# A change to a kernel

A Trainium2 kernel in raw Bass. Each change is traced through the code before it is run; then its result is given, and at the end why.

## The inputs

From the reference program:

~~~python
D_MODEL = 1024
BATCH = 1
SEQ = 512
DEPTH = 1
DEC_BATCH = 8
DEC_SEQ = 1
PAST_LEN = 4096
PAGE_SIZE = 128
D_MIX = D_MODEL
D_SSM = D_MIX // 2
D_GMLP = D_MIX - D_SSM
SSM_GROUP = 16
N_SSM_GROUPS = D_SSM // SSM_GROUP
SSM_STATE = 64
CHUNK = 128
N_GMLP_HEADS = 4
GMLP_HEAD = D_GMLP // N_GMLP_HEADS
N_EXPERT_GROUPS = 4
EXPERTS_PER_GROUP = 8
N_EXPERTS = N_EXPERT_GROUPS * EXPERTS_PER_GROUP
TOP_K_INNER = 2
D_EXPERT = D_MODEL // 2
D_IN = 2 * D_SSM + 2 * D_GMLP
EPS = 1e-6
DT_MIN = 1e-3
DT_MAX = 1e-1
kernel_name = 'hymba_s5_gmlp_hmoe_step'
~~~

The reference program's inputs, by name, type and shape:

~~~text
x_prompt: float32 [1, 512, 1024]
x_sample: float32 [8, 1, 1024]
state_ssm_re: float32 [1, 8, 32, 64]
state_ssm_im: float32 [1, 8, 32, 64]
norm1_g: float32 [1, 1024]
w_in: float32 [1, 1024, 2048]
lam_re: float32 [1, 32, 64]
lam_im: float32 [1, 32, 64]
log_dt: float32 [1, 32]
ssm_b_re: float32 [1, 32, 64, 16]
ssm_b_im: float32 [1, 32, 64, 16]
ssm_c_re: float32 [1, 32, 16, 64]
ssm_c_im: float32 [1, 32, 16, 64]
ssm_d: float32 [1, 32, 16]
gmlp_norm_g: float32 [1, 4, 128]
gmlp_w_s: float32 [1, 4, 128, 128]
gmlp_b_s: float32 [1, 4, 128]
out_norm_ssm_g: float32 [1, 512]
out_norm_gmlp_g: float32 [1, 512]
w_out: float32 [1, 1024, 1024]
norm2_g: float32 [1, 1024]
w_router_group: float32 [1, 1024, 4]
b_router_group: float32 [1, 4]
w_router_expert: float32 [1, 1024, 32]
b_router_expert: float32 [1, 32]
w_gate: float32 [1, 32, 1024, 512]
w_up: float32 [1, 32, 1024, 512]
w_down: float32 [1, 32, 512, 1024]
final_norm_g: float32 [1024]
~~~

## The kernel

This version passes the check below. Parts that the changes do not touch are left out, as marked.

~~~python
import itertools
import math
from contextlib import ExitStack
import concourse.bass as bass
from concourse import mybir
D = 1024
DS = 512
NP_, NS = 512, 8
NTOK = NP_ + NS
NT = 5
ROWS = [128, 128, 128, 128, NS]
KD = D // 128
NQ, NST = 16, 128
T = 4
# ... lines 15 to 20 left out
NG, EPG, NE = 4, 8, 32
DE = 512
C = 64
NX = 2 * NTOK // C
NSLOT, UNIT = 9, 4096
# ... lines 26 to 36 left out
def build(nc, a, o):
    f32, i32, bf16 = mybir.dt.float32, mybir.dt.int32, mybir.dt.bfloat16
    ALU, ACT, AX = mybir.AluOpType, mybir.ActivationFunctionType, mybir.AxisListType
    ctx = ExitStack()
    with ctx:
        def sb(name, shape, dt=f32):
            return ctx.enter_context(nc.sbuf_tensor(name, shape, dt))
# ... lines 44 to 50 stand in the diff
        def cut(at, *shape):
            n = math.prod(shape)
            names = "abcde"[:len(shape)]
            return front_c[:, at:at + n].rearrange(f"p ({' '.join(names)}) -> p {' '.join(names)}",
                                                   **dict(zip(names, shape)))
        def at_word(at, *shape):
            n = math.prod(shape)
            v = mem[:, at:at + n]
            names = "abcde"[:len(shape)]
            if len(shape) == 1:
                return v
            return v.rearrange(f"p ({' '.join(names)}) -> p {' '.join(names)}",
                               **dict(zip(names, shape)))
        def view(at, *shape):
            return at_word(ARENA + at, *shape)
# ... lines 66 to 109 left out
        part = cut(2848, NS, NQ)
# ... lines 111 to 119 left out
        hn2T = view(8808, KD, 128)
        hn2 = view(9832, 2, D)
        x2 = view(12288, NT, D)
        gfb = view(18432, D)
        xg = view(19456, 2, D)
        xgT = view(21504, 2, KD, C)
        hT = view(22528, 2, 4, C)
# ... lines 127 to 133 stand in the diff
        fx = tiny[:, 66:71]
        epsc = tiny[:, 71:72]
        halfpi = tiny[:, 72:73]
        g2 = tiny[:, 84:92]
        st = sb("st", [128, 64])
        def early(at, *shape):
            return view(22368 + at, *shape)
        def small(at, *shape):
            return view(23808 + at, *shape)
        def as_bf16(v):
            return v.bitcast(bf16)
        LG = early(0, NT, 36)
        s4 = early(180, 3, NG)
        s32 = early(192, 5, NE)
# ... lines 148 to 155 stand in the diff
        cw = small(106, 2, NT)
        rs = small(116, 8, NT)
        m8 = small(156, NT, 8)
        rowid = small(196, NT, 2)
        vals = small(206, NT, 2, 2)
        Wp, Wq, Wr, Wm = (small(226 + 10 * k, NT, 2) for k in range(4))
        sv = small(266, 2, 2)
# ... lines 163 to 165 left out
        row_oh = as_bf16(small(376, NT * C)).rearrange("p (t j c) -> p t j c", t=NT, j=2)
        oh12 = small(696, NT, 2, NE)
        brb = small(336, 36)
        xxg = view(17408, D)
        xyst = xxg
        xhT = view(23040, 4, C)
        xxgT = view(23296, KD, C)
        xsg = view(23296, DE)
        xhh = xsg
        xprod = view(17408, 2 * NT, NE)
        xtile = view(17728, 3, 2 * NT)
        xoh = as_bf16(view(17760, NT * (NX + 1))).rearrange("p (k x) -> p k x", k=2 * NT)
        xentry = as_bf16(view(17856, 2 * NT * (NX + 1))).rearrange("p (k x w) -> p k x w", k=2 * NT, w=2)
        xrow = view(18048, 4, NE)
        vi = sb("vi", [128, C])
        iot = vi[:, :]
        ids = view(18176, 4, 2 * NE)[0:C]
        ohb = sb("ohb", [128, NT, 32], bf16)
        trib = sb("trib", [128, 128], bf16)
# ... lines 185 to 197 stand in the diff
        x_in = [sem(f"x_in{u}") for u in range(2)]
        w_full = [sem(f"w_full{s}") for s in range(NSLOT)]
        pk_in, b_in, mid_in = map(sem, "pk_in b_in mid_in".split())
        st_out = sem("st_out")
        consts, ws_masked = sem("consts"), sem("ws_masked")
        dve_step, act_step, pool_step = sem("dve_step"), sem("act_step"), sem("pool_step")
        ms_rdy, xg_rdy, dt_rdy, ang_rdy, trig_rdy, rms_rdy, diag_rdy, rs_ps, hn_rdy = map(
            sem, "ms_rdy xg_rdy dt_rdy ang_rdy trig_rdy rms_rdy diag_rdy rs_ps hn_rdy".split())
        vb_ps, vbp_ps, vb_ev, z4_rdy, vbs_sum = map(
            sem, "vb_ps vbp_ps vb_ev z4_rdy vbs_sum".split())
        ptst_rdy, qt_rdy, turn_rdy, rot_rdy = map(sem, "ptst_rdy qt_rdy turn_rdy rot_rdy".split())
        xa_ps, ua_copied, ub_copied, pt_ps, pt_copied, m_ps, m_copied, v_ps, v_used = map(
            sem, "xa_ps ua_copied ub_copied pt_ps pt_copied m_ps m_copied v_ps v_used".split())
        ga_ps, sig_ev, gr, vbn, dec_rdy, dec_used, h_rdy, h0_rdy, hout_rdy = map(
            sem, "ga_ps sig_ev gr vbn dec_rdy dec_used h_rdy h0_rdy hout_rdy".split())
        s_ps, s_ev, ub_ps, u_ev, yb_rdy, sqb_rdy, sumb_ps, rtb_rdy, mixb_rdy = map(
            sem, "s_ps s_ev ub_ps u_ev yb_rdy sqb_rdy sumb_ps rtb_rdy mixb_rdy".split())
        y_ps, y_ev, ya_rdy, sqa_rdy, suma_ps, rta_rdy, mixa_rdy = map(
            sem, "y_ps y_ev ya_rdy sqa_rdy suma_ps rta_rdy mixa_rdy".split())
        o_ps, o_ev, o_sc = sem("o_ps"), sem("o_ev"), sem("o_sc")
        n2sq, n2rt, hn2_rdy, rest_in, x2T_ps, x2T_ev, lg_ps, lg_ev, wr_rdy, rt_rdy = map(
            sem, "n2sq n2rt hn2_rdy rest_in x2T_ps x2T_ev lg_ps lg_ev wr_rdy rt_rdy".split())
        hn2_out = [sem(f"hn2_out{u}") for u in range(2)]
        ex_in, ex_out, oh_rdy, pre_ps, tot_ps, slot_rdy, tbl_ps, tbl_rdy = map(
            sem, "ex_in ex_out oh_rdy pre_ps tot_ps slot_rdy tbl_ps tbl_rdy".split())
        iota_rdy, vals_rdy, xslot_rdy, xtbl_ps, xtbl_rdy = map(
            sem, "iota_rdy vals_rdy xslot_rdy xtbl_ps xtbl_rdy".split())
        gu_used, gu_half, ig_rdy, is_rdy = map(sem, "gu_used gu_half ig_rdy is_rdy".split())
        xx_ig, xx_in, xx_T, xx_Tev, xx_gu, xx_sg, xx_h, xx_hT, xx_hTev, xx_dn, xx_y0, xx_y1, xx_out = map(
            sem, ("xx_ig xx_in xx_T xx_Tev xx_gu xx_sg xx_h xx_hT xx_hTev xx_dn xx_y0 xx_y1 xx_out").split())
        xg_in = [sem(f"xg_in{u}") for u in range(2)]
        y_out = [sem(f"y_out{u}") for u in range(2)]
# ... lines 230 to 245 stand in the diff
            return ring[:, s, :].rearrange("p (k n) -> p k n", k=KD)
        def as4(s):
            return ring[:, s, :].rearrange("p (k n) -> p k n", k=4)
        def by_pair(ps):
            return ps[:, :, :].rearrange("p a (b c) -> p (a b) c", c=256)
# ... lines 251 to 253 left out
        def u_copy(ql, e, half):
            ps = (psA, psB)[half]
            src = ps[32 * ql:32 * ql + 32, :, 0:256].rearrange("p (m h) (b j) -> p j m h b", h=2, j=T)[:, 3 - e]
            dst = U[32 * e:32 * e + 32, :, NS:NS + NB].rearrange("p (x l) (h b) -> p l x h b", l=4, h=2)[:, ql, 2 * half:2 * half + 2]
            return dst, src
        U_SAMPLE = {3: 0, 0: NS + NB}
        def u_sample(ql, e, half):
            at, ps = U_SAMPLE[e], (psA, psB)[half]
            src = ps[32 * ql:32 * ql + 32, :, 256:256 + NS].rearrange("p (m h) n -> p h m n", h=2)[:, 1]
            dst = U[32 * e:32 * e + 32, :, at:at + NS].rearrange("p (x l) n -> p l x n", l=4)[:, ql, 2 * half:2 * half + 2]
            return dst, src
        own = {0: psA[:, 2:4, :], 1: psB[:, 0:2, :], 2: psB[:, 2:4, :], 3: psA[:, 2:4, :], 4: psA[:, 0:2, :]}
        def stored(eng, n, u):
            if not isinstance(n, int) or n > 0:
                eng.wait_ge(y_out[u], n * 16)
        @block.sync
        def _(sp):
            def unit(s, src):
                sp.dma_start(src[0], src[1]).then_inc(w_full[s], 16)
# ... lines 273 to 275 left out
            for t in range(NT):
                sp.dma_start(x2[0:ROWS[t], t, :], xsrc(t)).then_inc(x_in[t // 3], 16)
# ... lines 278 to 281 left out
            unit(7, (ring[:, 7, :], a["w_ub"]))
            sp.wait_ge(ga_ps, 4)
            unit(6, (ring[:, 6, :], a["w_out"][1]))
            sp.wait_ge(vbn, NT)
            sp.dma_start(o[6].rearrange("o b l n -> (o b l) n"), vbs[0:NS]).then_inc(st_out, 16)
            sp.wait_ge(hout_rdy, 1)
# ... lines 288 to 300 stand in the diff
            sp.dma_start(brb[:, NG:], a["b_router_expert"].to_broadcast([128, NE])).then_inc(rest_in, 16)
            sp.wait_ge(mixb_rdy, 4)
            sp.dma_start(wr, a["w_router"]).then_inc(rest_in, 16)
            sp.wait_ge(y_ps, 4)
            for j in range(3):
                load(0, j)
# ... lines 307 to 351 stand in the diff
                sp.dma_start(dst, x2[0:ROWS[t], t, :]).then_inc(f_out, 16)
            sp.wait_ge(f_out, 16 * NT)
        @block.scalar
        def _(act):
            A = nc.scalar.activation
            steps = [0]
            def link(ins):
                steps[0] += 1
                ins.then_inc(act_step, 1)
                act.wait_ge(act_step, steps[0])
# ... lines 362 to 396 left out
            def squares(t):
                v = vb[:, t, :] if t < 4 else vbs[0:NS]
                for h in range(NH):
                    A(vsq[:, t, 128 * h:128 * h + 128] if t < 4 else vsq_s[h][0:NS], v[:, 128 * h:128 * h + 128], ACT.Square,
                      accum_out=st[0:ROWS[t], 24 + 4 * t + h:25 + 4 * t + h])
# ... lines 402 to 418 left out
            r0, r1 = (rot[:, r].rearrange("p q b -> p (q b)") for r in range(2))
# ... lines 420 to 451 left out
            for m in range(4):
# ... lines 453 to 455 left out
                A(uT[:, m, :].rearrange("p (a n) -> p a n", a=2), psA[:, 2 * (m % 2):2 * (m % 2) + 2, 0:HALF], ACT.Gelu).then_inc(u_ev, 1)
            for m in range(4):
                act.wait_ge(yb_rdy, m + 1)
                A(sT[:, m, :], uT[:, m, :], ACT.Square).then_inc(sqb_rdy, 1)
# ... lines 460 to 462 left out
                A(yg[:, ql], by_pair(psB)[:, 2 * bank:2 * bank + 4, 0:YC], ACT.Gelu).then_inc(y_ev, 1)
            def root_of_sums(ready):
# ... lines 465 to 471 stand in the diff
            for m in range(4):
                act.wait_ge(ya_rdy, m + 1)
                A(sigT[:, m, :], mixA[:, m, :], ACT.Square).then_inc(sqa_rdy, 1)
# ... lines 475 to 477 left out
            def square(n, t):
# ... lines 479 to 481 left out
                act.wait_ge(o_ev, n + 1)
                A(hn2[0:r, n % 2, :], x2[0:r, t, :], ACT.Square, accum_out=ss[0:r, 0, t:t + 1]).then_inc(n2sq, 1)
# ... lines 484 to 513 left out
            def further(x0, x1, other):
                with act.If(x0 < x1), act.Fori(x0, x1) as x:
                    act.wait_ge(xx_gu, x + 1)
                    A(xsg[64:128], other[0:64, 1, :], ACT.Silu).then_inc(xx_sg, 1)
                    act.wait_ge(xx_hT, x + 1)
                    A(xhT, other[:, 2, 0:256].rearrange("p (k c) -> p k c", k=4), ACT.Copy).then_inc(xx_hTev, 1)
                    act.wait_ge(xx_dn, x + 1)
                    A(xyst[0:C, 0:512], other[0:64, 0, :], ACT.Copy).then_inc(xx_y0, 1)
            def tile_step(s, i, u, last=False, before=True, own=False):
                ps, other = (psA, psB)[u], (psA, psB)[1 - u]
                act.wait_ge(gu_ps, s + 1)
                A(sg[64:128, u, :], ps[0:64, 1, :], ACT.Silu).then_inc(sg_rdy, 1)
                if before:
                    tail(s - 1, i, 1 - u)
                x0 = act.value_load(xb[0:1, bass.ds(s, 1)], min_val=0, max_val=NX)
                x1 = act.value_load(xb[0:1, bass.ds(s + 1, 1)], min_val=0, max_val=NX)
                further(x0, x1, other)
                if own:
                    tail(s, i, u)
            def tail(s, n_stored, u):
                ps = (psA, psB)[u]
# ... lines 535 to 546 left out
            x0 = act.value_load(xb[0:1, NE - 1:NE], min_val=0, max_val=NX)
            x1 = act.value_load(xb[0:1, NE:NE + 1], min_val=0, max_val=NX)
            further(x0, x1, psA)
            act.wait_ge(gu_ps, NE)
            A(sg[64:128, 1, :], psB[0:64, 1, :], ACT.Silu).then_inc(sg_rdy, 1)
            A(fx[:, 0:1], epsc[:, :], ACT.Sqrt)
            act.wait_ge(hT_ps, NE)
            A(hT[:, 1, :, :], psB[:, 2, 0:256].rearrange("p (k c) -> p k c", k=4), ACT.Copy).then_inc(hT_ev, 1)
            act.wait_ge(dn_ps, NE)
            act.wait_ge(picks_rdy, 1)
            A(ylast[:, 0:512], psB[0:64, 3, :], ACT.Copy).then_inc(y_last, 1)
            A(ylast[:, 512:1024], psB[64:128, 3, :], ACT.Copy).then_inc(y_last, 1)
# ... lines 559 to 565 stand in the diff
        def _(dve):
            V = nc.vector
            steps = [0]
            def link(ins):
                steps[0] += 1
                ins.then_inc(dve_step, 1)
                dve.wait_ge(dve_step, steps[0])
            def tt(out, x, y, op):
                return V.tensor_tensor(out, x, y, op)
# ... lines 575 to 802 left out
            def top_two(n, t):
# ... lines 804 to 816 left out
                mine, hit, count = (s32[0:r, k, :] for k in range(3))
# ... lines 818 to 826 left out
            def place(n, t):
                r = ROWS[t]
                dve.wait_ge(pre_ps, (2, 2, 4, 4, 5)[n])
                before = psA[0:r, 1, 32 * n:32 * n + NE].unsqueeze(1).to_broadcast([r, 2, NE])
# ... lines 831 to 865 left out
                    place(2, 1)
            top_two(4, 3)
# ... lines 868 to 881 stand in the diff
            tt(ex[:, :, 0:NG], LG[:, :, 0:NG], R(0).unsqueeze(2).to_broadcast([128, NT, NG]), ALU.subtract)
            tt(ex[:, :, NG], m8[:, :, 1], m8[:, :, 0], ALU.subtract).then_inc(ex_in, 1)
            W = lambda ap: ap.rearrange("p t j -> p (t j)")
            xt, xs, d, one = (xrow[:, m, :] for m in range(4))
            V.memset(xb[0:1, 0:1], 0)
            dve.wait_ge(tot_ps, 1)
            link(V.tensor_scalar(xt, psB[:, 2, 0:NE], 1.0 / C, -(C / 2 + 0.5) / C, ALU.mult, ALU.add))
# ... lines 889 to 901 left out
            tt(xentry, xoh.unsqueeze(3).to_broadcast([128, 2 * NT, NX + 1, 2]),
               vals.rearrange("p t j w -> p (t j) w").unsqueeze(2).to_broadcast([128, 2 * NT, NX + 1, 2]), ALU.mult).then_inc(xslot_rdy, 1)
            def xT_copy(s, u):
                dve.wait_ge(xgT_ps, s + 1)
                tt(xgT[:, u], (psA, psB)[u][:, 0, :].rearrange("p (k c) -> p k c", k=KD),
                   g2.unsqueeze(2).to_broadcast([128, KD, C]), ALU.mult).then_inc(xgT_ev, 1)
            def tail(s, n_stored, u):
                dve.wait_ge(dn_ps, s + 1)
                stored(dve, n_stored, u)
                V.tensor_copy(yst[0:C, u, 512:1024], (psA, psB)[u][64:128, 3, :]).then_inc(y1_ev, 1)
            def further(x0, x1, ps, other):
                with dve.If(x0 < x1), dve.Fori(x0, x1) as x:
                    dve.wait_ge(xx_T, x + 1)
# ... lines 915 to 927 stand in the diff
                    tail(s - 1, i, 1 - u)
                x0 = dve.value_load(xb[0:1, bass.ds(s, 1)], min_val=0, max_val=NX)
                x1 = dve.value_load(xb[0:1, bass.ds(s + 1, 1)], min_val=0, max_val=NX)
                further(x0, x1, ps, other)
                if own:
# ... lines 933 to 939 stand in the diff
            link(V.reciprocal(R(2), R(1)))
            link(V.tensor_scalar(R(3), ex[:, :, NG], 1.0, None, ALU.add))
# ... lines 942 to 986 stand in the diff
                r = ROWS[t]
# ... lines 988 to 995 stand in the diff
                    add_last(n + 1, LAST_ORDER[n + 1])
                scaled(n, t)
        @block.gpsimd
        def _(pool):
            G = nc.gpsimd
            steps = [0]
            def link(ins):
                steps[0] += 1
                ins.then_inc(pool_step, 1)
                pool.wait_ge(pool_step, steps[0])
            def tt(out, x, y, op):
                return G.tensor_tensor(out, x, y, op)
# ... lines 1008 to 1025 left out
            G.iota(iot, [[1, C]], base=0, channel_multiplier=0, allow_small_or_imprecise_dtypes=True).then_inc(iota_rdy, 1)
# ... lines 1027 to 1030 left out
            link(tt(part, L1[1], h0T[:, 1], ALU.mult))
            link(tt(hnew[:, 0], hnew[:, 0], part, ALU.subtract))
            tt(hnew[:, 1], L1[0], h0T[:, 1], ALU.mult)
            link(tt(part, L1[1], h0T[:, 0], ALU.mult))
            tt(hnew[:, 1], hnew[:, 1], part, ALU.add).then_inc(consts, 1)
# ... lines 1036 to 1048 stand in the diff
            pool.wait_ge(hn2_out[0], 48)
            pool.wait_ge(hn2_out[1], 32)
            def gather(dst, rows_ap):
                return G.indirect_dma_start(out=dst, out_offset=None, in_=hn2_d[:, :],
# ... lines 1053 to 1110 stand in the diff
            tile_step(0, 0, 0, before=False, own=True)
            tile_step(1, 0, 1, before=False, own=True)
            tile_step(2, 0, 0, before=False)
            with pool.Fori(1, NE // 2 - 2) as i:
                tile_step(i * 2 + 1, i, 1)
# ... lines 1116 to 1125 stand in the diff
        @block.tensor
        def _(pe):
            def mm(out, lhsT, rhs, start, stop):
                return nc.tensor.matmul(out, lhsT, rhs, start=start, stop=stop, skip_group_check=True)
# ... lines 1130 to 1334 left out
            def further_table():
                pe.wait_ge(xslot_rdy, 1)
                for n, (t, j) in enumerate(itertools.product(range(NT), range(2))):
                    r = ROWS[t]
                    ins = mm(psA[0:C, 3, 128:128 + 2 * (NX + 1)], row_oh[0:r, t, j, :], xentry[0:r, 2 * t + j].rearrange("p x w -> p (x w)"),
                             n == 0, n == 2 * NT - 1)
                ins.then_inc(xtbl_ps, 1)
            def x_T(out, x):
# ... lines 1343 to 1355 stand in the diff
            def h_T(out, h):
# ... lines 1357 to 1378 stand in the diff
                    wait_before(xx_h, x + 1)
# ... lines 1380 to 1419 stand in the diff
            x1_first = pe.value_load(xb[0:1, 1:2], min_val=0, max_val=NX)
# ... lines 1421 to 1451 stand in the diff
            for n, t in enumerate(LAST_ORDER):
                if t == 3:
                    pe.wait_ge(f_sum, 1)
                for h in range(2):
                    if n == 0 and h:
                        pe.wait_ge(y_last, 2)
                    ins = mm(LAST_PS[t][:, h, :], picks[:, 128 * t:128 * t + ROWS[t]], ylast[:, 512 * h:512 * h + 512], True, True)
                ins.then_inc(f_ps, 1)
# ... lines 1460 to 1510 left out
~~~

## The check

Each version is built for the chip and then run in the instruction-level simulator with its race detector on. The run must end, and the outputs must be finite and agree with the reference within bounds. A version can fail by a data race, a semaphore race, a deadlock, NaN or inf, wrong values, a read of memory that it has not written, or a refusal by the build. The simulator fills memory that was never written with NaN and refuses most reads of bytes that still belong to an earlier tile. The race detector takes semaphore waits and drains, with what follows from them, as order. Queue order serves between TensorE's matmuls and transposes, except in the row-tile case below; on another engine it does not order a compute instruction's write after an earlier compute instruction's read, whatever the distance. It also counts as data races, when nothing orders them, two engines on one PSUM bank and 32-partition quadrant, reads included; two matmuls from different row tiles of one tiling mode into one bank and quadrant; and two Pool instructions in which different Q7 cores both read or both write the same 16 partitions, the cores being counted from each operand's start partition. A wait on an engine's compute instruction covers its earlier compute instructions. Most reads of SBUF or PSUM bytes last written under another tensor's name are refused, padding included.

## Change 1, to the kernel above

~~~diff
--- before.py
+++ after.py
@@ -44,7 +44,7 @@
         def sem(name):
             return ctx.enter_context(nc.semaphore(name))
         hn2_d = nc.dram_tensor("hn2_d", (NTOK, D), f32, kind="Internal").ap()
-        y2_d = nc.dram_tensor("y2_d", (2 * NTOK, D), f32, kind="Internal").ap()
+        sum_d = nc.dram_tensor("sum_d", (NTOK, D), f32, kind="Internal").ap()
         mem = sb("mem", [128, ARENA + 24928])
         ring = mem[:, 0:NSLOT * UNIT].rearrange("p (s n) -> p s n", n=UNIT)
         front_c = sb("front_c", [128, 3072])
@@ -127,7 +127,7 @@
         yst = cut(0, 2, D)
         gated = cut(2048, 2, DE)
         sg, hh = gated, gated
-        yin = ring[:, 0:3, :].rearrange("p s (c n) -> p (s c) n", n=D)
+        fsq = at_word(0, NT, D)
         ident = sb("ident", [128, 128])
         tiny = sb("tiny", [128, 96])
         ss = tiny[:, 34:66].rearrange("p (a n) -> p a n", a=4)
@@ -148,8 +148,8 @@
         wr = early(400, KD, 36)
         entry = as_bf16(early(688, NT * 2 * NE)).rearrange("p (t j e w) -> p t j e w", t=NT, j=2, e=NE)
         pr = early(1008, 2, NE)
-        tbl = small(0, NE, 2)[0:C].bitcast(i32)
-        tblx = small(64, NX + 1, 2)[0:C].bitcast(i32)
+        tbl = small(0, NE)[0:C].bitcast(i32)
+        tblx = small(64, NX + 1)[0:C].bitcast(i32)
         ig = small(100, 2)[0:C].bitcast(i32)
         isc = small(102, 2)[0:C].bitcast(i32)
         igx = small(104, 2)[0:C].bitcast(i32)
@@ -185,13 +185,15 @@
         oneb = sb("oneb", [128, 128], bf16)
         iof = iot[:, 0:NE]
         xb = sb("xb", [1, NE + 1], i32)
-        zeros = at_word(46656, D)
         ylast = yst[64:128, 1, :]
         picks = yst[64:128, 0, 0:NTOK]
         tokens = yst[64:128, 1, 0:NTOK]
-        of_last = small(1016, 2, NT, 2)
-        cw3 = as_bf16(small(1040, NT * 2 * 2)).rearrange("p (t j w) -> p t j w", t=NT, j=2)
-        tok_cw = tiny[64:128, 92:94]
+        cwm = small(1016, NT, 2)
+        cw3 = as_bf16(small(1026, NT * 3)).rearrange("p (t j w) -> p t j w", t=NT, j=2)
+        cwt = small(1041, NE + NX + 1)[64:128]
+        cwx = small(1092, 1)[64:128]
+        wentry = as_bf16(view(18432, NT * (NE + NX + 1) * 3)).rearrange("p (k e w) -> p k e w", k=2 * NT, w=3)
+        tok_last = tiny[64:128, 92:93]
         psA = ctx.enter_context(nc.psum_tensor("psA", [128, 4, 512], f32))
         psB = ctx.enter_context(nc.psum_tensor("psB", [128, 4, 512], f32))
         in_k = [sem(f"in_k{k}") for k in range(KD // 2)]
@@ -230,16 +232,19 @@
         xgT_ps, xgT_ev, gu_ps, sg_rdy, h_done, hT_ps, hT_ev, dn_ps, y0_ev, y1_ev = map(
             sem, "xgT_ps xgT_ev gu_ps sg_rdy h_done hT_ps hT_ev dn_ps y0_ev y1_ev".split())
         y_in = [sem(f"y_in{t}") for t in range(NT)]
-        zero_rdy, zero_out, tokens_rdy, cw3_rdy, cw_ps, picks_rdy, rest_out, y_last = map(
-            sem, "zero_rdy zero_out tokens_rdy cw3_rdy cw_ps picks_rdy rest_out y_last".split())
-        f_acc, f_ps, f_sum, f_sq, f_rt, f_done, f_out = map(sem, "f_acc f_ps f_sum f_sq f_rt f_done f_out".split())
+        x2_out, tokens_rdy, wentry_rdy, cwt_rdy, cw_ps, picks_rdy, rest_out, y_last = map(
+            sem, "x2_out tokens_rdy wentry_rdy cwt_rdy cw_ps picks_rdy rest_out y_last".split())
+        f_ps, f_sum, f_sq, f_rt, f_done, f_out = map(sem, "f_ps f_sum f_sq f_rt f_done f_out".split())
         block = ctx.enter_context(nc.Block())
         w_gu = a["w_gu"]
         w_dn = a["w_down"]
         ORDER = (0, 4, 1, 2, 3)
         LAST_ORDER = (0, 1, 2, 4, 3)
         LAST_PS = {0: psA[:, 0:2, :], 1: psA[:, 2:4, :], 2: psB[:, 0:2, :], 4: psB[0:NS, 2:4, :], 3: psA[:, 0:2, :]}
-        PRIOR = [0] * 6 + [2, 3, 0]
+        PRIOR = {6: 2, 7: 3}
+        def place_of(e, j):
+            q = 3 * e + j
+            return q % NSLOT, (q // NSLOT + 1 + PRIOR.get(q % NSLOT, 0)) * 16
         X_ROWS = [3, 2]
         IN_GROUP = [0, 1, 2, 2, 3, 3, 3, 3]
         def as8(s):
@@ -288,13 +293,15 @@
             for r in range(2):
                 sp.dma_start(o[2 + r], hfin[:, r]).then_inc(st_out, 16)
                 sp.dma_start(o[4 + r], hnew[:, r]).then_inc(st_out, 16)
-            sp.wait_ge(zero_rdy, 1)
-            sp.dma_start(y2_d[0:1024, :].rearrange("(a p) n -> p a n", p=128), zeros.unsqueeze(1).to_broadcast([128, 8, D])).then_inc(zero_out, 16)
-            sp.dma_start(y2_d[1024:2 * NTOK, :], zeros[0:2 * NTOK - 1024]).then_inc(zero_out, 16)
             sp.wait_ge(ub_ps, 4)
             unit(7, (ring[:, 7, :], a["w_out"][0]))
             def load(e, j):
-                unit(3 * (e % 3) + j, (ring[:, 3 * (e % 3) + j, :], w_dn[e] if j == 2 else w_gu[2 * e + j]))
+                s, _ = place_of(e, j)
+                unit(s, (ring[:, s, :], w_dn[e] if j == 2 else w_gu[2 * e + j]))
+            def store_sum(n):
+                t = ORDER[n]
+                sp.wait_ge(o_ev, n + 1)
+                sp.dma_start(sum_d[t * 128:t * 128 + ROWS[t], :], x2[0:ROWS[t], t, :]).then_inc(x2_out, 16)
             sp.wait_ge(s_ev, NH)
             sp.dma_start(g2, a["norm2_g"]).then_inc(rest_in, 16)
             sp.dma_start(brb[:, 0:NG], a["b_router_group"].to_broadcast([128, NG])).then_inc(rest_in, 16)
@@ -307,45 +314,32 @@
             sp.wait_ge(ya_rdy, 1)
             for j in range(3):
                 load(1, j)
+            for n in range(NT - 1):
+                store_sum(n)
             sp.wait_ge(o_ps, NT)
             load(2, 0)
             load(2, 1)
+            store_sum(NT - 1)
             sp.wait_ge(lg_ps, NT)
             sp.wait_ge(hn2_out[0], 48)
             sp.wait_ge(hn2_out[1], 32)
             load(2, 2)
-            for e in range(3, 6):
-                if e == 3:
+            for q in range(NSLOT, 3 * NE):
+                e_old, j_old = (q - NSLOT) // 3, (q - NSLOT) % 3
+                if e_old == 0 and j_old == 0:
                     sp.wait_ge(gu_half, 1)
+                elif j_old < 2:
+                    sp.wait_ge(gu_used, e_old + 1)
                 else:
-                    sp.wait_ge(gu_used, e - 2)
-                load(e, 0)
-                sp.wait_ge(gu_used, e - 2)
-                load(e, 1)
-                sp.wait_ge(dn_ps, e - 2)
-                load(e, 2)
-            with sp.Fori(1, (NE - 5) // 3) as i:
-                for g in range(3):
-                    e = i * 3 + (3 + g)
-                    sp.wait_ge(gu_used, i * 3 + (g + 1))
-                    for j in range(2):
-                        sp.dma_start(ring[:, 3 * g + j, :], w_gu[bass.ds(e * 2 + j, 1)].rearrange("e p n -> p (e n)")).then_inc(w_full[3 * g + j], 16)
-                    sp.wait_ge(dn_ps, i * 3 + (g + 1))
-                    sp.dma_start(ring[:, 3 * g + 2, :], w_dn[bass.ds(e, 1)].rearrange("e p n -> p (e n)")).then_inc(w_full[3 * g + 2], 16)
-            for e in range(NE - 2, NE):
-                sp.wait_ge(gu_used, e - 2)
-                load(e, 0)
-                load(e, 1)
-                sp.wait_ge(dn_ps, e - 2)
-                load(e, 2)
+                    sp.wait_ge(dn_ps, e_old + 1)
+                load(q // 3, q % 3)
             sp.dma_start(gfb, a["final_norm_g"].unsqueeze(0).to_broadcast([128, D])).then_inc(rest_in, 16)
             sp.wait_ge(rest_out, 1)
             sp.wait_ge(y_out[0], 16 * (NE // 2))
             sp.wait_ge(y_out[1], 16 * (NE // 2 - 1))
+            sp.wait_ge(dn_ps, NE - 1)
             for t in LAST_ORDER:
-                for c in range(2):
-                    r0 = c * NTOK + t * 128
-                    sp.dma_start(yin[0:ROWS[t], 2 * t + c, :], y2_d[r0:r0 + ROWS[t], :]).then_inc(y_in[t], 16)
+                sp.dma_start(x2[0:ROWS[t], t, :], sum_d[t * 128:t * 128 + ROWS[t], :]).then_inc(y_in[t], 16)
             for n, t in enumerate(LAST_ORDER):
                 sp.wait_ge(f_done, n + 1)
                 dst = o[0][0, t * 128:(t + 1) * 128, :] if t < 4 else o[1].rearrange("b l d -> (b l) d")
@@ -465,7 +459,6 @@
                 A(rrow.rearrange("p (a n) -> p a n", a=2), psA[:, 0:2, 0:HALF], ACT.Sqrt, scale=1.0 / DS, bias=epsc[:, :]).then_inc(ready, 1)
             y_gelu(0)
             act.wait_ge(sumb_ps, 1)
-            act.wait_ge(zero_out, 32)
             root_of_sums(rtb_rdy)
             for ql in range(1, 4):
                 y_gelu(ql)
@@ -559,7 +552,7 @@
             for n, t in enumerate(LAST_ORDER):
                 r = ROWS[t]
                 act.wait_ge(f_sum, n + 1)
-                A(yin[0:r, 2 * t, :], x2[0:r, t, :], ACT.Square, accum_out=fx[0:r, t:t + 1]).then_inc(f_sq, 1)
+                A(fsq[0:r, t, :], x2[0:r, t, :], ACT.Square, accum_out=fx[0:r, t:t + 1]).then_inc(f_sq, 1)
                 act.wait_ge(f_sq, n + 1)
                 A(ss[0:r, 2, t:t + 1], fx[0:r, t:t + 1], ACT.Sqrt, scale=1.0 / D, bias=epsc[0:r, :]).then_inc(f_rt, 1)
         @block.vector
@@ -868,14 +861,11 @@
             place(4, 3)
             def rows_of(out, ps, n):
                 hi, lo = (ps[0:C, 0:2 * n].rearrange("c (t w) -> c t w", w=2)[:, :, w] for w in range(2))
-                v, none, row, less = (ids[:, k, 0:n] for k in range(4))
+                v, none = (ids[:, k, 0:n] for k in range(2))
                 link(V.tensor_scalar(none, hi, 8.0, None, ALU.mult))
                 link(tt(v, none, lo, ALU.add))
                 link(V.tensor_scalar(none, v, 0.0, float(INVALID + 1), ALU.is_equal, ALU.mult))
-                link(V.scalar_tensor_tensor(row, v, -1.0, none, ALU.add, ALU.add))
-                link(V.tensor_scalar(less, row, float(NTOK), float(-NTOK), ALU.is_ge, ALU.mult))
-                tt(out[:, :, 0], less, row, ALU.add)
-                return V.tensor_copy(out[:, :, 1], row)
+                return V.scalar_tensor_tensor(out, v, -1.0, none, ALU.add, ALU.add)
             dve.wait_ge(tbl_ps, 1)
             rows_of(tbl, psA[:, 3, :], NE).then_inc(tbl_rdy, 1)
             R = lambda j: rs[:, j, :]
@@ -915,13 +905,13 @@
                     tt(xxgT, ps[:, 0, :].rearrange("p (k c) -> p k c", k=KD),
                        g2.unsqueeze(2).to_broadcast([128, KD, C]), ALU.mult).then_inc(xx_Tev, 1)
                     dve.wait_ge(xx_sg, x + 1)
-                    V.tensor_tensor(xhh[0:64], xsg[64:128], other[64:128, 1, :], ALU.mult).then_inc(xx_h, 1)
+                    V.scalar_tensor_tensor(xhh[0:64], xsg[64:128], cwx, other[64:128, 1, :], ALU.mult, ALU.mult).then_inc(xx_h, 1)
                     dve.wait_ge(xx_dn, x + 1)
                     V.tensor_copy(xyst[0:C, 512:1024], other[64:128, 0, :]).then_inc(xx_y1, 1)
             def tile_step(s, i, u, last=False, before=True, own=False):
                 ps, other = (psA, psB)[u], (psA, psB)[1 - u]
                 dve.wait_ge(sg_rdy, s + 1)
-                V.tensor_tensor(hh[0:64, u, :], sg[64:128, u, :], ps[64:128, 1, :], ALU.mult).then_inc(h_done, 1)
+                V.scalar_tensor_tensor(hh[0:64, u, :], sg[64:128, u, :], cwt[:, s:s + 1], ps[64:128, 1, :], ALU.mult, ALU.mult).then_inc(h_done, 1)
                 if not last:
                     xT_copy(s + 1, 1 - u)
                 if before:
@@ -933,7 +923,6 @@
                     tail(s, i, u)
             dve.wait_ge(xtbl_ps, 1)
             rows_of(tblx, psA[:, 3, 128:512], NX + 1).then_inc(xtbl_rdy, 1)
-            xT_copy(0, 0)
             dve.wait_ge(xtbl_rdy, 1)
             dve.wait_ge(ex_out, 1)
             link(V.tensor_reduce(R(1), ex[:, :, 0:NG], AX.X, ALU.add))
@@ -942,45 +931,39 @@
             link(V.reciprocal(R(3), R(3)))
             link(tt(cw[:, 0, :], R(3), R(2), ALU.mult))
             link(tt(cw[:, 1, :], cw[:, 0, :], ex[:, :, NG], ALU.mult))
-            left, part = of_last[:, 0], of_last[:, 1]
-            link(tt(left, oh12[:, :, :, NE - 1], Wm, ALU.mult))
-            link(tt(left, left, cw.rearrange("p j t -> p t j"), ALU.mult))
+            cwj = cw.rearrange("p j t -> p t j")
+            link(V.tensor_copy(cwm, cwj))
             for k in range(3):
-                link(V.tensor_copy(cw3[:, :, :, k], left))
+                link(V.tensor_copy(cw3[:, :, :, k], cwm))
                 if k < 2:
-                    link(V.tensor_copy(part, cw3[:, :, :, k]))
-                    link(tt(left, left, part, ALU.subtract))
-            V.memset(cw3[:, :, :, 3], 0.0).then_inc(cw3_rdy, 1)
+                    link(tt(cwm, cwm, cw3[:, :, :, k], ALU.subtract))
+            cw3k = cw3.rearrange("p t j w -> p (t j) w").unsqueeze(2)
+            link(tt(wentry[:, :, NE:, :], xoh.unsqueeze(3).to_broadcast([128, 2 * NT, NX + 1, 3]),
+                    cw3k.to_broadcast([128, 2 * NT, NX + 1, 3]), ALU.mult))
+            link(tt(cw3, cw3, Wm.unsqueeze(3).to_broadcast([128, NT, 2, 3]), ALU.mult))
+            tt(wentry[:, :, 0:NE, :], oh12.rearrange("p t j e -> p (t j) e").unsqueeze(3).to_broadcast([128, 2 * NT, NE, 3]),
+               cw3k.to_broadcast([128, 2 * NT, NE, 3]), ALU.mult).then_inc(wentry_rdy, 1)
+            xT_copy(0, 0)
+            dve.wait_ge(cw_ps, 1)
+            V.tensor_reduce(cwt, psB[64:128, 3, 0:3 * (NE + NX + 1)].rearrange("c (e w) -> c e w", w=3), AX.X, ALU.add).then_inc(cwt_rdy, 1)
+            dve.wait_ge(cwt_rdy, 1)
             tile_step(0, 0, 0, before=False, own=True)
-            dve.wait_ge(zero_out, 32)
             dve.wait_ge(tokens_rdy, 1)
-            dve.wait_ge(cw_ps, 1)
-            V.tensor_copy(tok_cw[:, 0:1], tbl[:, NE - 1, 0:1])
-            link(V.tensor_reduce(tok_cw[:, 1:2], psB[0:C, 3, 0:3], AX.X, ALU.add))
-            V.tensor_scalar(picks, tokens, tok_cw[:, 0:1], tok_cw[:, 1:2], ALU.is_equal, ALU.mult).then_inc(picks_rdy, 1)
+            link(V.tensor_copy(tok_last, tbl[:, NE - 1:NE]))
+            V.tensor_scalar(picks, tokens, tok_last, None, ALU.is_equal).then_inc(picks_rdy, 1)
             tile_step(1, 0, 1, before=False, own=True)
             tile_step(2, 0, 0, before=False)
-            with dve.Fori(1, NE // 2 - 1) as i:
-                tile_step(i * 2 + 1, i, 1)
-                tile_step(i * 2 + 2, i, 0)
+            for s in range(3, NE - 1):
+                tile_step(s, (s - 1) // 2, s % 2)
             tail(NE - 2, NE // 2 - 1, 0)
             x0 = dve.value_load(xb[0:1, NE - 1:NE], min_val=0, max_val=NX)
             x1 = dve.value_load(xb[0:1, NE:NE + 1], min_val=0, max_val=NX)
             further(x0, x1, psB, psA)
             dve.wait_ge(sg_rdy, NE)
-            V.tensor_tensor(hh[0:64, 1, :], sg[64:128, 1, :], psB[64:128, 1, :], ALU.mult).then_inc(h_done, 1)
-            def add_rows(t):
-                r = ROWS[t]
-                dve.wait_ge(y_in[t], 32)
-                for j in range(2):
-                    ins = V.scalar_tensor_tensor(x2[0:r, t, :], yin[0:r, 2 * t + j, :], cw[0:r, j, t:t + 1], x2[0:r, t, :],
-                                                 ALU.mult, ALU.add)
-                    if j == 0:
-                        link(ins)
-                ins.then_inc(f_acc, 1)
+            V.scalar_tensor_tensor(hh[0:64, 1, :], sg[64:128, 1, :], cwt[:, NE - 1:NE], psB[64:128, 1, :], ALU.mult, ALU.mult).then_inc(h_done, 1)
             def add_last(n, t):
                 dve.wait_ge(f_ps, n + 1)
-                dve.wait_ge(f_acc, n + 1)
+                dve.wait_ge(y_in[t], 16)
                 x2t = x2[0:ROWS[t], t, :].rearrange("p (a n) -> p a n", a=2)
                 tt(x2t, x2t, LAST_PS[t], ALU.add).then_inc(f_sum, 1)
             def scaled(n, t):
@@ -988,8 +971,6 @@
                 dve.wait_ge(f_rt, n + 1)
                 link(V.reciprocal(ss[0:r, 3, t:t + 1], ss[0:r, 2, t:t + 1]))
                 V.scalar_tensor_tensor(x2[0:r, t, :], x2[0:r, t, :], ss[0:r, 3, t:t + 1], gfb[0:r], ALU.mult, ALU.mult).then_inc(f_done, 1)
-            for t in LAST_ORDER:
-                add_rows(t)
             add_last(0, LAST_ORDER[0])
             for n, t in enumerate(LAST_ORDER):
                 if n + 1 < NT:
@@ -1036,13 +1017,12 @@
             pool.wait_ge(m_ps, 1)
             G.memset(H[:, :, :, NS:NS + 1], 0.0).then_inc(h0_rdy, 1)
             pool.wait_ge(s_ev, NH)
-            G.memset(zeros, 0.0).then_inc(zero_rdy, 1)
             pool.wait_ge(st_out, 16 * 5)
             pool.wait_ge(rta_rdy, 1)
             G.iota(tokens, [[1, NTOK]], base=0, channel_multiplier=0, allow_small_or_imprecise_dtypes=True).then_inc(tokens_rdy, 1)
             pool.wait_ge(tokens_rdy, 1)
             for j in range(2):
-                ins = G.iota(rowid[:, :, j], [[128, NT]], base=j * NTOK + 1, channel_multiplier=1,
+                ins = G.iota(rowid[:, :, j], [[128, NT]], base=1, channel_multiplier=1,
                              allow_small_or_imprecise_dtypes=True)
             ins.then_inc(vals_rdy, 1)
             pool.wait_ge(tbl_rdy, 1)
@@ -1053,58 +1033,63 @@
                                             in_offset=bass.IndirectOffsetOnAxis(ap=rows_ap, axis=0),
                                             bounds_check=NTOK - 1, oob_is_err=False)
             def scatter(src, rows_ap):
-                return G.indirect_dma_start(out=y2_d[:, :], out_offset=bass.IndirectOffsetOnAxis(ap=rows_ap, axis=0),
-                                            in_=src, in_offset=None, bounds_check=2 * NTOK - 1, oob_is_err=False)
+                return G.indirect_dma_start(out=sum_d[:, :], out_offset=bass.IndirectOffsetOnAxis(ap=rows_ap, axis=0),
+                                            in_=src, in_offset=None, bounds_check=NTOK - 1, oob_is_err=False, compute_op=ALU.add)
             def wait_before(signal, count):
                 count = count if isinstance(count, int) else pool.to_reg(count)
                 pool.wait_ge(tbl_rdy, 1)
                 pool.wait_ge(signal, count)
             def fetch_first(s):
-                gather(xg[0:C, s, :], tbl[:, s, 0:1]).then_inc(xg_in[s], 16)
+                gather(xg[0:C, s, :], tbl[:, s:s + 1]).then_inc(xg_in[s], 16)
             def fetch(s, u):
-                G.tensor_copy(ig[:, u:u + 1], tbl[:, bass.ds(s, 1), 0]).then_inc(ig_rdy, 1)
+                G.tensor_copy(ig[:, u:u + 1], tbl[:, bass.ds(s, 1)]).then_inc(ig_rdy, 1)
                 wait_before(ig_rdy, s - 1)
                 gather(xg[0:C, u, :], ig[:, u:u + 1]).then_inc(xg_in[u], 16)
-            def store(s, n_stored, u):
+            def store(s, n_stored, u, x_own):
                 stored(pool, n_stored, u)
-                G.tensor_copy(isc[:, u:u + 1], tbl[:, bass.ds(s, 1), 1]).then_inc(is_rdy, 1)
+                G.tensor_copy(isc[:, u:u + 1], tbl[:, bass.ds(s, 1)]).then_inc(is_rdy, 1)
                 wait_before(y0_ev, s + 1)
                 pool.wait_ge(y1_ev, s + 1)
                 pool.wait_ge(is_rdy, s + 1)
+                stored(pool, n_stored + u, 1 - u)
+                with pool.If(x_own > 0):
+                    wait_before(xx_out, x_own * 16)
                 scatter(yst[0:C, u, :], isc[:, u:u + 1]).then_inc(y_out[u], 16)
             def fetch_further(x):
                 if not isinstance(x, int):
                     with pool.If(x > 0):
                         wait_before(xx_out, x * 16)
-                G.tensor_copy(igx[:, :], tblx[:, bass.ds(x, 1), :].rearrange("c t w -> c (t w)")).then_inc(xx_ig, 1)
+                G.tensor_copy(cwx, cwt[:, bass.ds(x + NE, 1)])
+                G.tensor_copy(igx[:, 0:1], tblx[:, bass.ds(x, 1)]).then_inc(xx_ig, 1)
                 wait_before(xx_ig, x + 1)
                 gather(xxg[0:C, :], igx[:, 0:1]).then_inc(xx_in, 16)
-            def further(x0, x1):
+            def further(x0, x1, n_stored, u):
                 with pool.If(x0 < x1), pool.Fori(x0, x1) as x:
+                    stored(pool, n_stored, u)
                     wait_before(xx_y0, x + 1)
                     pool.wait_ge(xx_y1, x + 1)
-                    scatter(xyst[0:C, :], igx[:, 1:2]).then_inc(xx_out, 16)
+                    scatter(xyst[0:C, :], igx[:, 0:1]).then_inc(xx_out, 16)
                     with pool.If(x + 1 < x1):
                         fetch_further(x + 1)
-            def tile_step(s, i, u, last=False, before=True, own=False, ahead=True):
+            def tile_step(s, i, u, before=True, own=False, ahead=True):
                 if ahead:
                     pool.wait_ge(xgT_ps, s + 1)
                     fetch(s + 2, u)
+                x0 = pool.value_load(xb[0:1, bass.ds(s, 1)], min_val=0, max_val=NX)
                 if before:
-                    store(s - 1, i, 1 - u)
-                x0 = pool.value_load(xb[0:1, bass.ds(s, 1)], min_val=0, max_val=NX)
+                    store(s - 1, i, 1 - u, x0)
                 x1 = pool.value_load(xb[0:1, bass.ds(s + 1, 1)], min_val=0, max_val=NX)
-                further(x0, x1)
-                if not last:
-                    x_next = pool.value_load(xb[0:1, bass.ds(s + 2, 1)], min_val=0, max_val=NX)
-                    with pool.If(x1 < x_next):
-                        fetch_further(x1)
+                further(x0, x1, 0 if isinstance(s, int) and s == 0 else i + 1, 1 - u)
+                x_next = pool.value_load(xb[0:1, bass.ds(s + 2, 1)], min_val=0, max_val=NX)
+                with pool.If(x1 < x_next):
+                    fetch_further(x1)
                 if own:
-                    store(s, i, u)
+                    store(s, i, u, x1)
             fetch_first(0)
             fetch_first(1)
-            pool.wait_ge(zero_out, 32)
+            pool.wait_ge(x2_out, 16 * NT)
             pool.wait_ge(xtbl_rdy, 1)
+            pool.wait_ge(cwt_rdy, 1)
             x_first = pool.value_load(xb[0:1, 1:2], min_val=0, max_val=NX)
             with pool.If(x_first > 0):
                 fetch_further(0)
@@ -1116,10 +1101,10 @@
                 tile_step(i * 2 + 2, i, 0)
             tile_step(NE - 3, NE // 2 - 2, 1)
             tile_step(NE - 2, NE // 2 - 2, 0, ahead=False)
-            store(NE - 2, NE // 2 - 1, 0)
             x0 = pool.value_load(xb[0:1, NE - 1:NE], min_val=0, max_val=NX)
+            store(NE - 2, NE // 2 - 1, 0, x0)
             x1 = pool.value_load(xb[0:1, NE:NE + 1], min_val=0, max_val=NX)
-            further(x0, x1)
+            further(x0, x1, NE // 2, 0)
             with pool.If(x1 > 0):
                 wait_before(xx_out, x1 * 16)
             G.memset(igx[:, 0:1], 0).then_inc(rest_out, 1)
@@ -1343,13 +1328,14 @@
                 for k in range(KD):
                     ins = tr(out[:, C * k:C * k + C], x[:, 128 * k:128 * k + 128])
                 return ins
-            def gate_up(out, xT, g, n, halfway=None):
+            def gate_up(out, xT, e, halfway=None):
                 for k in range(KD):
                     if k == 4 and halfway:
                         halfway()
+                    unit, count = place_of(e, k // 4)
                     if k % 4 == 0:
-                        pe.wait_ge(w_full[3 * g + k // 4], (n + (1 + PRIOR[3 * g + k // 4])) * 16)
-                    w = as8(3 * g + k // 4)
+                        pe.wait_ge(w_full[unit], count)
+                    w = as8(unit)
                     mm(out[0:64], xT[:, k, :], w[:, k % 4, :], k == 0, k == KD - 1)
                     ins = mm(out[64:128], xT[:, k, :], w[:, 4 + k % 4, :], k == 0, k == KD - 1)
                 return ins
@@ -1357,22 +1343,23 @@
                 for k in range(4):
                     ins = tr(out[:, C * k:C * k + C], h[:, 128 * k:128 * k + 128])
                 return ins
-            def down(out, hT_, g, n):
-                pe.wait_ge(w_full[3 * g + 2], (n + (1 + PRIOR[3 * g + 2])) * 16)
+            def down(out, hT_, e):
+                unit, count = place_of(e, 2)
+                pe.wait_ge(w_full[unit], count)
                 for k in range(4):
                     for h in range(2):
-                        ins = mm(out[64 * h:64 * h + 64], hT_[:, k, :], as4(3 * g + 2)[:, k, 512 * h:512 * h + 512], k == 0, k == 3)
+                        ins = mm(out[64 * h:64 * h + 64], hT_[:, k, :], as4(unit)[:, k, 512 * h:512 * h + 512], k == 0, k == 3)
                 return ins
             def wait_before(signal, count):
                 count = count if isinstance(count, int) else pe.to_reg(count)
                 pe.wait_ge(slot_rdy, 1)
                 pe.wait_ge(signal, count)
-            def further(x0, x1, ps, other, g, n, n_xT, half_used=None, release=True):
+            def further(x0, x1, ps, other, e, n_xT, half_used=None, release=True):
                 with pe.If(x0 < x1), pe.Fori(x0, x1) as x:
                     wait_before(xx_in, (x + 1) * 16)
                     x_T(ps[:, 0, :], xxg[0:C]).then_inc(xx_T, 1)
                     pe.wait_ge(xx_Tev, x + 1)
-                    gate_up(other[:, 1, :], xxgT, g, n, (lambda: half_used(x + 1 >= x1)) if half_used else None).then_inc(xx_gu, 1)
+                    gate_up(other[:, 1, :], xxgT, e, (lambda: half_used(x + 1 >= x1)) if half_used else None).then_inc(xx_gu, 1)
                     if release:
                         with pe.If(x + 1 >= x1):
                             pe.drain().then_inc(gu_used, 1)
@@ -1380,40 +1367,49 @@
                     h_T(other[:, 2, :], xhh[0:64]).then_inc(xx_hT, 1)
                     pe.wait_ge(xx_hTev, x + 1)
                     pe.wait_ge(xgT_ev, n_xT)
-                    down(other[:, 0, :], xhT, g, n).then_inc(xx_dn, 1)
+                    down(other[:, 0, :], xhT, e).then_inc(xx_dn, 1)
                     pe.wait_ge(xx_y0, x + 1)
                     pe.wait_ge(xx_y1, x + 1)
-            def tile_step(i, j, last=False, before=True, own=False, split=False):
-                s, u, g = i * 6 + j, j % 2, j % 3
+            def weights_table():
+                pe.wait_ge(wentry_rdy, 1)
+                for n, (t, j) in enumerate(itertools.product(range(NT), range(2))):
+                    r = ROWS[t]
+                    ins = mm(psB[64:128, 3, 0:3 * (NE + NX + 1)], row_oh[0:r, t, j, :], wentry[0:r, 2 * t + j].rearrange("p e w -> p (e w)"),
+                             n == 0, n == 2 * NT - 1)
+                ins.then_inc(cw_ps, 1)
+            def tile_step(s, last=False, before=True, own=False, split=False):
+                u = s % 2
                 ps, other = (psA, psB)[u], (psA, psB)[1 - u]
-                g_before, n, n_before = (g - 1) % 3, i * 2 + j // 3, i * 2 + (j - 1) // 3
                 pe.wait_ge(xgT_ev, s + 1)
                 if split:
                     x0, x1 = x0_first, x1_first
                 def half_used(none_left):
                     with pe.If(none_left):
                         pe.drain().then_inc(gu_half, 1)
-                gate_up(ps[:, 1, :], xgT[:, u], g, n, (lambda: half_used(x0 >= x1)) if split else None).then_inc(gu_ps, 1)
+                def halfway():
+                    half_used(x0 >= x1)
+                    weights_table()
+                gate_up(ps[:, 1, :], xgT[:, u], s, halfway if split else None).then_inc(gu_ps, 1)
                 if before:
                     wait_before(h_done, s)
                     h_T(other[:, 2, :], hh[0:64, 1 - u, :]).then_inc(hT_ps, 1)
                 if not last:
-                    wait_before(xg_in[1 - u], (i * 3 + ((j + 1) // 2 + 1)) * 16)
+                    wait_before(xg_in[1 - u], ((s + 1) // 2 + 1) * 16)
                     x_T(other[:, 0, :], xg[0:C, 1 - u, :]).then_inc(xgT_ps, 1)
                 if before:
                     pe.wait_ge(hT_ev, s)
-                    down(other[:, 3, :], hT[:, 1 - u], g_before, n_before).then_inc(dn_ps, 1)
+                    down(other[:, 3, :], hT[:, 1 - u], s - 1).then_inc(dn_ps, 1)
                 if not split:
                     x0 = pe.value_load(xb[0:1, bass.ds(s, 1)], min_val=0, max_val=NX)
                     x1 = pe.value_load(xb[0:1, bass.ds(s + 1, 1)], min_val=0, max_val=NX)
                 with pe.If(x0 >= x1):
                     pe.drain().then_inc(gu_used, 1)
-                further(x0, x1, ps, other, g, n, s + 2 if not last else s + 1, half_used if split else None)
+                further(x0, x1, ps, other, s, s + 2 if not last else s + 1, half_used if split else None)
                 if own:
                     wait_before(h_done, s + 1)
                     h_T(ps[:, 2, :], hh[0:64, u, :]).then_inc(hT_ps, 1)
                     pe.wait_ge(hT_ev, s + 1)
-                    down(ps[:, 3, :], hT[:, u], g, n).then_inc(dn_ps, 1)
+                    down(ps[:, 3, :], hT[:, u], s).then_inc(dn_ps, 1)
             keep_busy(8)
             further_table()
             x0_first = pe.value_load(xb[0:1, 0:1], min_val=0, max_val=NX)
@@ -1421,31 +1417,24 @@
             keep_busy(14)
             pe.wait_ge(xg_in[0], 16)
             x_T(psA[:, 0, :], xg[0:C, 0, :]).then_inc(xgT_ps, 1)
-            tile_step(0, 0, before=False, own=True, split=True)
-            pe.wait_ge(cw3_rdy, 1)
-            for n, (t, j) in enumerate(itertools.product(range(NT), range(2))):
-                r = ROWS[t]
-                ins = mm(psB[0:C, 3, 0:4], row_oh[0:r, t, j, :], cw3[0:r, t, j, :], n == 0, n == 2 * NT - 1)
-            ins.then_inc(cw_ps, 1)
-            pe.wait_ge(picks_rdy, 1)
-            tile_step(0, 1, before=False, own=True)
-            tile_step(0, 2, before=False)
+            tile_step(0, before=False, own=True, split=True)
+            tile_step(1, before=False, own=True)
+            tile_step(2, before=False)
             for s in range(3, NE - 1):
-                tile_step(0, s)
+                tile_step(s)
             pe.wait_ge(h_done, NE - 1)
             h_T(psA[:, 2, :], hh[0:64, 0, :]).then_inc(hT_ps, 1)
             pe.wait_ge(hT_ev, NE - 1)
-            down(psA[:, 3, :], hT[:, 0], (NE - 2) % 3, (NE - 2) // 3).then_inc(dn_ps, 1)
+            down(psA[:, 3, :], hT[:, 0], NE - 2).then_inc(dn_ps, 1)
             x0 = pe.value_load(xb[0:1, NE - 1:NE], min_val=0, max_val=NX)
             x1 = pe.value_load(xb[0:1, NE:NE + 1], min_val=0, max_val=NX)
             pe.wait_ge(xgT_ev, NE)
-            g, n = (NE - 1) % 3, (NE - 1) // 3
-            further(x0, x1, psB, psA, g, n, NE, release=False)
-            gate_up(psB[:, 1, :], xgT[:, 1], g, n).then_inc(gu_ps, 1)
+            further(x0, x1, psB, psA, NE - 1, NE, release=False)
+            gate_up(psB[:, 1, :], xgT[:, 1], NE - 1).then_inc(gu_ps, 1)
             pe.wait_ge(h_done, NE)
             h_T(psB[:, 2, :], hh[0:64, 1, :]).then_inc(hT_ps, 1)
             pe.wait_ge(hT_ev, NE)
-            down(psB[:, 3, :], hT[:, 1], g, n).then_inc(dn_ps, 1)
+            down(psB[:, 3, :], hT[:, 1], NE - 1).then_inc(dn_ps, 1)
             pe.wait_ge(y_last, 1)
             pe.wait_ge(y0_ev, NE - 1)
             pe.wait_ge(y1_ev, NE - 1)
~~~

### Trace

1. Hunks in order.
- `y2_d` (1040 rows) becomes `sum_d` (520 rows).
- `yin` becomes `fsq` in ring words 0..5119.
- `tbl`, `tblx` lose a column.
- `zeros`, `of_last` go; `cwm`, three-part `cw3`, `cwt`, `cwx`, `wentry`, `tok_last` come.
- Semaphores: `zero_*`, `cw3_rdy`, `f_acc` out; `x2_out`, `wentry_rdy`, `cwt_rdy` in. `PRIOR` becomes a dict with `place_of`.
- SP: zero fill out, `store_sum` in, weight loop unrolled, one `y_in` load per t.
- ACT: `zero_out` wait out, `fsq`.
- DVE: `rows_of` shortened, weights enter `hh`, `cwt` reduce in psB bank 3, loop unrolled, `add_rows` out.
- Pool: scatter with add, serialising waits, `cwx` copy.
- PE: `weights_table` at the half of tile 0, slots from `place_of`.

2. Sizes. NX = 1040 // 64 = 16, so NE + NX + 1 = 49. `wentry` is 5·49·3 = 735 words = 1470 bf16 = 10·49·3, at 18432..19166, between the end of `ids` (18432) and `xg` (19456). `cwm` 1016..1025, `cw3` 1026..1040, `cwt` 1041..1089, `cwx` 1092; `oh12` ends at 1016. The last, 23808 + 1093 = 24901, is below 24928. The `wentry` bytes alias `gfb`, which SP loads after `gu_used` 29, well after `cw_ps`.

3. Do the weight slots agree? Expert 4, j = 1: q = 13, slot 4, count 2·16; the old form gave 3·1+1 = 4 and n = 1. Slot 6 adds 2, slot 7 adds 3, as before. The first reload, q = 9, waits `gu_half`; q = 10 waits `gu_used` 1; q = 11 waits `dn_ps` 1; the last, q = 95, has e_old 28, j_old 2 and waits `dn_ps` 29. A tile's further passes, which also read the down slot, precede that tile's own `down`, so the count protects them.

4. `store_sum`: SP waits `o_ev` n+1, the count ACT waits for before squaring the same `x2` tile. Can SP stall there? Experts 0 and 1 are already queued in slots 0..5, and `w_out` sits in 6 and 7, so the output products need nothing behind this wait. ORDER puts t = 4 second, rows 512..519. Pool waits `x2_out` at 16·5, the whole sum, before any scatter.

5. The tables. `rowid` has base 1 for both j, so `rows_of` gives the token, or INVALID for an empty slot. INVALID's value is in a left-out line; the old code subtracted NTOK from it and still had to miss the gather's bound, so it lies beyond NTOK − 1. `rows_of` writes int32 `out` directly, [64, 32] and [64, 17].

6. Splitting the weight: k = 0 copies `cwm` to bf16 and subtracts, k = 1 likewise, k = 2 copies the rest. The further part uses unmasked `cw3` with `xoh`, linked; then `cw3` is multiplied by `Wm`, linked; then the first 32 columns are written. Each write after a read is behind a `link`. `xoh` lies inside `xxg`: can Pool's first further gather overwrite it? Pool passes `cwt_rdy` first, which follows `wentry_rdy`.

7. `weights_table`: output psB[64:128, 3, 0:147], 588 bytes, in one bank. `row_oh` and `wentry` are both bf16. The open group of `gate_up` is in psA bank 1, so by the Trainium skill's PSUM page its `first_mm` leaves those bits alone. DVE reduces after `cw_ps`. The next bank 3 write is tile 1's `down`, behind `hT_ev` 2 and so behind `h_done` 2, which DVE issues after the reduce. Removing PE's `picks_rdy` wait therefore exposes nothing here.

8. Is there a cycle around tile 0? DVE issues `wentry_rdy` before `xT_copy(0, 0)`; PE needs `xgT_ev` 1, then `wentry_rdy`; DVE then needs `cw_ps`. `xg_in[0]` and `xg_in[1]` come from `fetch_first`, before Pool's `cwt_rdy` wait. A further tile of expert 0 is fetched after `cwt_rdy`, and PE meets `xx_in` only after the table. No cycle.

9. `hh`: sg[64:128] and `cwt` both start at 64 in SBUF, with one PSUM tensor input. `cwx` starts at 64 too. Pool writes `cwx`, then `igx` with `xx_ig`; the gather follows that wait, and DVE's use follows `xx_in` through PE and ACT. Overwriting `cwx` for x+1 comes after `xx_out`, hence after `xx_y1`. On Pool's cores, `cwx` at 64 runs on cores 0..3, while the `rowid` iota put cores 4..7 there; the chain `vals_rdy`, tables, `tbl_rdy` separates them. The `ig`, `isc` and `igx` copies stay on partitions 0..63.

10. Accumulating scatters into `sum_d` are the main risk: the DMA page warns that an accumulate loses writes landing in between. Stores: `store(0,0,0)` waits none; `store(1,0,1)` waits y_out[0] ≥ 16. In tile 3 (i = 1, u = 1), `store(2,1,0)` waits y_out[0] ≥ 16 and y_out[1] ≥ 16. In tile 4, `store(3,1,1)` waits y_out[1] ≥ 16 and y_out[0] ≥ 32. Middle, i = 7: `store(14,7,0)` waits 7·16 on both. Last, `store(30,15,0)`: 15·16 on both. Each is every earlier store exactly.

11. Further scatters against these: from s = 1 on, tile s waits y_out[1−u] at i+1. For s = 1 that is 1 (store 0), for s = 2 it is 1 (store 1), for s = 29 it is 15, and at the end 16. Between further scatters, `fetch_further` waits `xx_out`, x·16. Then `store` waits `x_own * 16`, with x0 = xb[s] covering experts through s−1, or x1 for its own tile. All scatters form one chain. Within one scatter, rows repeat only for INVALID, which the bound drops, since a token's two experts differ. The builder's acceptance of `compute_op` is not shown; accumulation from GpSimd is the form the skill allows.

12. DVE's unrolled loop covers s = 3..30 with i = (s−1)//2, the old pairs; `tail(30, 15, 0)` follows. `cwt[:, s:s+1]` is static, which explains the unrolling.

13. The end. SP waits `rest_out`, which follows all `xx_out`, then y_out at 16·16 and 15·16, so expert 31 alone is missing. `x2` reloads overwrite bytes whose stores were waited through `x2_out`. `add_last` waits `f_ps` and `y_in` 16, one DMA each. `picks` carries only ones, as `hh` is already weighted; PE reaches `picks` after `y_last`, and ACT waited `picks_rdy` before it. `fsq` covers slots 0 and 1, last read by expert 30's `gate_up`, ordered through `f_ps` and `f_sum`.

14. The removed `zero_out` waits were for the zero fill, now gone. DVE's `picks` write still has `tokens_rdy`, behind `st_out` and `rta_rdy`. ACT's `root_of_sums` still waits `sumb_ps`; whether some other ordering leaned on the removed wait lies in left-out lines.

15. No fault was found. The riskiest new access is the accumulating scatter into `sum_d`, closed by `stored(pool, n_stored + u, 1 - u)` with the `xx_out` waits. What remains is the builder's view of the new arguments and the unseen aliases. The forecast is a pass.

Verdict before the run: it passes the check (chance of passing: 77 in 100).

### Result

The version failed with a data race.

~~~text
RaceCondition: Serialization hazard (Pool instruction with Q7 core 4 reading SBUF partitions 64-79 then Pool instruction with Q7 core 0 reading SBUF partitions 64-79): the earlier instruction completes at semaphore $222 >= 80 and engine Pool has only waited for $222 >= 64 when the current instruction issues; two Q7 cores both reading, or both writing, the same 16 SBUF partitions at the same time can corrupt data and hang the Pool engine (seen on trn2 hardware). Make the Pool engine wait for the earlier instruction's completion before it issues the current one.
Earlier instruction:
I-3550 :  PL DMACopy out=[dt.float32@mem_set+45056:[[49504, 64], [1, 1024]]] in=[dt.float32@hn2_d_set:[[1024, 520], [1, 1024]], dt.int32@mem_set+48485:[[49504, 64], [1, 1]], R[Pool_val_519_3548]] queue=qPoolDynamic mode=Copy oob_is_err=False cce_op=AluOpType.bypass single_packet=False ant_dge_precooked=False  update:S[xg_in1]+=16
Current instruction:
I-3685 :  PL TensorCopy out=[dt.float32@mem_set+3217732:[[49504, 64], [1, 1]]] in=[dt.float32@mem_set:R[Pool_tmp_3691][[49504, 64], [1, 1]]] 
~~~

## Trying a fix

The message pairs two Pool instructions. The earlier one fills xg[:, 1] (45056 − ARENA 24576 = 20480) with indices ig[:, 1] (48485 − 24576 = 23909); $222 >= 80 is its fifth gather, `fetch(9, 1)`, while Pool is sure only of the fourth, 64. The current one writes partition 64, word 49476, which is `cwx` at 23808 + 1092: the added `G.tensor_copy(cwx, cwt[...])` in `fetch_further`. Counted from its start partition, core 0 reads partitions 64-79, which the check gives to core 4 for the gather. Nothing between `fetch` and `fetch_further` waits for that gather. Step 9 compared the copy only with the iota. The repair must take this read off Pool. ACT can copy after `xx_gu`; `xx_sg` publishes it, and `xx_hT` protects the previous value. A wait for each gather would be needed in several places.

~~~diff
--- before.py
+++ after.py
@@ -508,4 +508,5 @@
                 with act.If(x0 < x1), act.Fori(x0, x1) as x:
                     act.wait_ge(xx_gu, x + 1)
+                    A(cwx, cwt[:, bass.ds(x + NE, 1)], ACT.Copy)
                     A(xsg[64:128], other[0:64, 1, :], ACT.Silu).then_inc(xx_sg, 1)
                     act.wait_ge(xx_hT, x + 1)
@@ -1060,5 +1061,4 @@
                     with pool.If(x > 0):
                         wait_before(xx_out, x * 16)
-                G.tensor_copy(cwx, cwt[:, bass.ds(x + NE, 1)])
                 G.tensor_copy(igx[:, 0:1], tblx[:, bass.ds(x, 1)]).then_inc(xx_ig, 1)
                 wait_before(xx_ig, x + 1)
~~~

Pool's per-tile copies again start at partition 0, so their cores match the gather's. `cwt` is ready for ACT, since `xx_gu` follows DVE's `xx_Tev` and Pool's `cwt_rdy` wait. DVE reads `cwx` after `xx_sg`, and ACT rewrites it only after `xx_hT`, which follows `xx_h`. No count or space changes. The new risks are a register-held input offset on ACT and a later fault in the accumulating stores or the final reload. A pass is likely. Chance of passing: 80 in 100.

The patched version passed the check.

The pass bears out the cause: with the `cwx` copy on ACT, the reported pair is gone, and no second fault showed (the patched version was not run on a chip). The patch cures the fault, since no Pool compute copy in the loop starts at partition 64 any more. It gives up no part of the change; the copy now stands on ACT between the `xx_gu` wait and the `Silu` of each further pass. The try says that the repair must take the read off Pool, which is too strong: a Pool wait for the open gather's completion before the `cwx` copy would also order the pair.

## Why change 1 failed

The deciding rule is in the check and the message: two Pool instructions in which different Q7 cores both read, or both write, the same 16 partitions need a wait for the earlier one's completion or an explicit drain between them, and a gather counts as such an instruction. Before the change the Pool copies beside these gathers used `[0:C]`. The two-core hazard is real on trn2, where by the message it can corrupt data and hang the Pool engine.

The trace in hindsight. Step 9 went wrong. It did count cores from partition 64, but compared `cwx` only with the `rowid` iota and closed on "The `ig`, `isc` and `igx` copies stay on partitions 0..63". It compared Pool's compute instructions only, not its gathers, and looked at the copy's write but not at its read of `cwt`.

The code prints `fetch(s + 2, u)` ahead of `fetch_further(x1)` in one `tile_step`, with no wait on `xg_in` by Pool between them. That open gather beside an operand starting at 64 was visible. That the check has core 4 of a 64-row gather read partitions 64-79 is stated by the message alone, not by the printed operand shapes.

Step 15 therefore ranked the wrong access as riskiest. The scatter counts of steps 10 and 11 recount correctly, and the patched version passed with them unchanged.

To carry over. When a change adds a Pool compute instruction, count the cores of each operand from its start partition and compare them with every Pool instruction that may still be running, indirect DMAs included: reads against reads and writes against writes on the same 16 partitions. For each open gather, find the completion count that Pool's waits cover, directly or through another engine.
